# A change to a kernel

A Trainium2 kernel in Tile. Each change is traced through the code before it is run; then its result is given, and at the end why.

## The inputs

From the reference program:

~~~python
D_MODEL = 1024
BATCH = 1
SEQ = 128
DEPTH = 2
DEC_BATCH = 1
DEC_SEQ = 512
PAST_LEN = 128
GRID_W = 64
N_DIRS = 2
D_A = D_MODEL // 4
RW_HEAD = 64
H_A = D_A // RW_HEAD
LORA_W = 64
LORA_A = 64
LORA_G = 128
D_B = D_MODEL // 2
DIFF_DH = 64
H_B = D_B // (2 * DIFF_DH)
D_C = D_MODEL // 4
HY_ORDER = 2
HY_DIRS = 2
HY_BANDS = 16
HY_EMB = 1 + 2 * HY_BANDS
HY_FFN = 64
HY_TARGET = 1e-2
HY_SHORT_PCT = 0.3
HY_LONG_PCT = 1.5
D_FF = 4 * D_MODEL
ROPE_BASE = 10000.0
Q_BLOCK = 128
RMS_EPS = 1e-6
GN_EPS = 64e-5
COL_SIZES = (3 * D_A, 2 * LORA_W, 2 * LORA_A, LORA_G, D_B, D_B, D_B, 3 * D_C)
IN_COLS = sum(COL_SIZES)
kernel_name = 'hybrid_rwkv7_diffattn_hyena_dit_step'
_first_inputs = setup_inputs
_narrow_inputs = setup_inputs
~~~

The reference program's inputs, by name, type and shape:

~~~text
x_prompt: float32 [1, 128, 1024]
x_sample: float32 [1, 512, 1024]
state_rwkv: float32 [1, 2, 2, 4, 64, 64]
cache_k: float32 [1, 2, 128, 4, 2, 64]
cache_v: float32 [1, 2, 128, 4, 128]
c: float32 [1, 1024]
c_ctx: float32 [1024]
w_mod: float32 [2, 1024, 6144]
b_mod: float32 [2, 6144]
g_mix_pre: float32 [2, 1024]
g_mix_post: float32 [2, 1024]
g_ffn_pre: float32 [2, 1024]
g_ffn_post: float32 [2, 1024]
w_in: float32 [2, 1024, 3456]
rwkv_conv: float32 [2, 3, 768]
rwkv_w0: float32 [2, 2, 256]
rwkv_w2: float32 [2, 2, 64, 256]
rwkv_a0: float32 [2, 2, 256]
rwkv_a2: float32 [2, 2, 64, 256]
rwkv_g2: float32 [2, 128, 256]
rwkv_kk: float32 [2, 256]
rwkv_ka: float32 [2, 256]
rwkv_rk: float32 [2, 4, 64]
rwkv_ln_w: float32 [2, 256]
rwkv_ln_b: float32 [2, 256]
diff_lq1: float32 [2, 64]
diff_lk1: float32 [2, 64]
diff_lq2: float32 [2, 64]
diff_lk2: float32 [2, 64]
diff_subln: float32 [2, 128]
hy_conv_w: float32 [2, 3, 768]
hy_conv_b: float32 [2, 768]
hy_w1: float32 [2, 33, 64]
hy_b1: float32 [2, 64]
hy_freq: float32 [2, 64]
hy_w2: float32 [2, 64, 64]
hy_b2: float32 [2, 64]
hy_w3: float32 [2, 64, 1024]
hy_decay: float32 [2, 256]
hy_bias: float32 [2, 2, 256]
w_out: float32 [2, 1024, 1024]
w_ff1: float32 [2, 1024, 4096]
w_ff2: float32 [2, 4096, 1024]
~~~

## The kernel

This version passes the check below. Parts that the changes do not touch are left out, as marked.

~~~python
import math
from contextlib import ExitStack
import numpy as np
import concourse.bass as bass
import concourse.tile as tile
from concourse import mybir
F32 = mybir.dt.float32
F32R = mybir.dt.float32r
F16 = mybir.dt.float16
AF = mybir.ActivationFunctionType
ALU = mybir.AluOpType
AX = mybir.AxisListType
PSUM = bass.MemoryType.PSUM
P = 128
NL = 2
TL = 512
TC = 128
T = TL + TC
NT = T // P
D = 1024
KD = D // P
CW = math.exp(-0.5)
MAGIC = 1.5 * 2.0 ** 23
TWO_PI_HI = 6.28125
TWO_PI_LO = 2.0 * math.pi - 6.28125
V_GMP, V_GFP, V_RCONV, V_W0, V_A0, V_KK, V_KA, V_RK, V_LNW, V_LNB = 0, 8, 16, 34, 38, 42, 44, 46, 48, 50
V_HCONV, V_HCB, V_HBIAS, V_SUBLN, V_B1, V_FREQ, V_B2 = 52, 70, 76, 80, 81, 82, 83
NV = 84
def _round12(x):
    m, e = np.frexp(np.asarray(x, np.float64))
    return np.ldexp(np.rint(m * 4096.0) / 4096.0, e)
def _hl(c):
    h = _round12(c)
    return h.astype(np.float32), _round12(c - h).astype(np.float32)
def _consts():
# ... lines 36 to 59 left out
    cs = np.stack([np.tile(np.cos(ang), (2, 1)), np.tile(np.sin(ang) * sgn, (2, 1))], 1)
# ... lines 61 to 82 left out
    def pack(ms):
        out = []
        for m in ms:
            h, l = _hl(m)
            for q in (h, l):
                out.append(q.reshape(-1, P, q.shape[1]).transpose(1, 0, 2).reshape(P, -1))
        return np.ascontiguousarray(np.stack(out, 1).reshape(P, -1))
# ... lines 90 to 94 left out
class Net:
    def __init__(self, ctx, tc, I, O, dbg=None, nl=NL):
        self.ctx, self.tc, self.nc, self.I, self.O = ctx, tc, tc.nc, I, O
        self.dbg = dbg or {}
        self.nl = nl
        self.n = 0
        self.rr = self.nff = 0
    def psum(self, c, **kw):
        for nm, n in kw.items():
            self.n += 1
            setattr(self, nm, c.enter_context(self.tc.tile_pool(name=f"{nm}_{self.n}", bufs=n, space=PSUM,
                                                                reuse_waits="tile")))
    def sb(self, c, name, bufs, side=None):
        self.n += 1
        kw = {} if side is None else {"side": side}
        return c.enter_context(self.tc.tile_pool(name=f"{name}_{self.n}", bufs=bufs, reuse_waits="tile", **kw))
    def t(self, pool, shape, dt=F32, tag=None, nm=None, bufs=None):
        self.n += 1
        nm = nm or tag
        kw = {} if bufs is None else {"bufs": bufs}
        return pool.tile(shape, dt, name=f"{nm}_{self.n}", tag=tag, **kw)
    def split(self, h, l, src, he="v", le="v"):
        self.copy(he, h, src)
        eng = {"v": self.nc.vector, "g": self.nc.gpsimd}[le]
        eng.tensor_tensor(out=l, in0=src, in1=h.bitcast(F32), op=ALU.subtract)
    def copy(self, e, out, in_):
        if e == "a":
            self.nc.scalar.copy(out, in_)
        elif e == "v":
            self.nc.vector.tensor_copy(out, in_)
        else:
            self.nc.gpsimd.tensor_copy(out, in_)
    def pairA(self, dt, nm):
        x = self.t(self.pA, [P, 2, T], dt, "A", nm)
        return x[:, 0], x[:, 1]
    def pb2(self, nm="b2"):
        return self.t(self.b2, [P, 2, 512], F32, "b2", nm)
    def phz(self, nm="hz"):
        return self.t(self.hz, [P, 2, 512], F32, "hz", nm)
    def pb1(self, nm="b1"):
        return self.t(self.b1, [P, 512], F32, "b1", nm)
    def pc1(self, nm="c1"):
        return self.t(self.c1, [P, 512], F32, "c1", nm)
    def tr(self, out, in_):
        self.nc.tensor.transpose(out, in_, self.ident)
    def mm3(self, out, a, b, first, last):
        nc = self.nc
        nc.tensor.matmul(out, a[0], b[0], start=first, stop=False)
        nc.tensor.matmul(out, a[0], b[1], start=False, stop=False)
        nc.tensor.matmul(out, a[1], b[0], start=False, stop=last)
    def hl_tiles(self, pool):
        if pool is None:
            return self.t(self.pwh, [P, 1024], F32R, "wh"), self.t(self.pwl, [P, 1024], F32R, "wl")
        return tuple(self.t(pool, [P, 1024], F32R, tg) for tg in ("sh", "sl"))
    def load_w(self, src, pool=None, he=None):
        nc = self.nc
        r = self.t(self.pwr, [P, 1024], F32, "wr")
        nc.sync.dma_start(r, src)
        h, l = self.hl_tiles(pool)
        self.rr += 1
        self.split(h, l, r, he=he or ("a" if self.rr % 2 else "v"), le="g" if self.rr % 3 == 0 else "v")
        return h, l
    def col(self, i, n=1, p0=0, p1=P):
        return self.vec[p0:p1, i:i + n]
    def setup(self):
        nc, tc, ctx, I = self.nc, self.tc, self.ctx, self.I
        ep = lambda *a, **k: ctx.enter_context(tc.tile_pool(*a, **k))
# ... lines 162 to 168 left out
        def cload(name, shape, dt=F32):
            x = self.t(pc, shape, dt, name)
            (nc.sync if dt == F32 else nc.gpsimd).dma_start(x, I["k_" + name])
            return x
# ... lines 173 to 196 left out
        nc, I = self.nc, self.I
# ... lines 198 to 208 left out
        nlam = self.t(pl, [P, 1], F32, "nlam")
# ... lines 210 to 222 left out
    def mod_bias(self, l, g, pool):
        bm = self.mt(pool, "mbias")
        self.nc.gpsimd.memset(bm, 0.0)
        for j in range(4):
            self.nc.sync.dma_start(bm[32 * j:32 * j + 2], self.I["bmod"][l, g, j])
        return bm
    def mod_group(self, l, g, pool, res):
        nc, I = self.nc, self.I
        bm = None
        ps = self.t(self.pm, [P, 512], F32, self.pmtag, "psmod")
# ... lines 233 to 259 left out
    def mt(self, pool, nm):
        return self.t(pool, [P, 512 if pool is self.pn else T], F32, "S", nm)[:, :512]
    def mod_cols(self, rows):
        ps = self.t(self.pm, [P, 512], F32, self.pmtag, "pscol")
        for q in range(4):
            self.tr(ps[:, q * P:(q + 1) * P], rows[:, q * P:(q + 1) * P])
        v = ps.rearrange("p (q j c) -> p j q c", q=4, j=4)
        return lambda j: lambda a: v[:, j + a, :, 0:2]
    def mod_scale(self, ps, gi, nm, vec):
        g = self.t(self.pl, [P, KD, 2], F32, nm)
        for a in range(2):
            gain = vec[:, gi + 4 * a:gi + 4 * a + 4].unsqueeze(2).to_broadcast([P, 4, 2])
            self.nc.vector.scalar_tensor_tensor(out=g[:, 4 * a:4 * a + 4], in0=ps(a), scalar=1.0, in1=gain,
                                                op0=ALU.add, op1=ALU.mult)
        return g
    def mod_shift(self, ps, nm):
        s = self.t(self.pl, [P, KD, 2], F32, nm)
        for a in range(2):
            self.nc.vector.tensor_copy(s[:, 4 * a:4 * a + 4], ps(a))
        return s
    def mod_rows(self, rows, js):
        d = self.t(self.pd, [2, 1024], F32, f"grow{self.n}")
        for a, j in enumerate(js):
            self.nc.sync.dma_start(d[:, a * 512:a * 512 + 512], rows[32 * j:32 * j + 2])
        return d
    def mod_gate(self, d, pool):
        out = []
        for c in range(2):
            g = self.t(pool, [P, 1024], F32, f"gate{c}", bufs=1)
            self.nc.sync.dma_start(g, d[c:c + 1].partition_broadcast(P))
            out.append(g.rearrange("p (a b) -> p a b", a=2))
        return out
    def mods(self, l, pool):
        rs = []
        yield from self.mod_group(l, 0, pool, rs)
        cols = self.mod_cols(rs[0])
        self.S1 = self.mod_shift(cols(0), "S1")
        self.G1 = self.mod_scale(cols(2), V_GMP, "G1", self.vecs[l])
        yield
# ... lines 299 to 311 left out
    def rstd(self, pool, ss, n, eps, shape, nm="rstd"):
        r = self.t(pool, shape, F32, nm + "m")
        self.nc.gpsimd.tensor_scalar(out=r, in0=ss, scalar1=1.0 / n, scalar2=eps, op0=ALU.mult, op1=ALU.add)
        o = self.t(pool, shape, F32, nm)
        self.last_rstd = self.nc.gpsimd.tensor_tensor(
            out=o, in0=r, in1=self.mhalf[:shape[0]].to_broadcast(shape), op=ALU.pow).ins
        return o
    def denseA(self, src, act, apart=False, he=None):
        h, l = self.load_w(src, he=he)
        ps = self.pb2("psA")
        def mm(k, i, a, b, hf):
            self.nc.tensor.matmul(ps[:, hf, :320], (h, l)[a][:, k * P:(k + 1) * P],
                                  act[b][k][:, hf * 320:hf * 320 + 320],
                                  start=k == 0 and i == 0, stop=k == KD - 1 and i == 2)
        parts = ((0, 0, 0), (1, 0, 1), (2, 1, 0))
# ... lines 327 to 331 left out
        else:
            for k in range(KD):
                for p in parts:
                    for hf in range(2):
                        mm(k, *p, hf)
        return ps[:, :, :320]
    def denseB(self, pss, srcs, act, order=None, need=None, he=None):
        n = len(srcs)
        order = order or range(n)
        for q, i in enumerate(order):
            for k in (2 * i, 2 * i + 1) if need else ():
                need(k)
            w = self.load_w(srcs[i], he=he)
            for j in range(NT):
                self.pairs(pss[j], w, act, i, j, q == 0, q == n - 1)
    def pairs(self, ps, w, act, i, j, first, last):
        for kk in range(2):
            k = 2 * i + kk
            a = (act[0][k][:, j * P:(j + 1) * P], act[1][k][:, j * P:(j + 1) * P])
            b = (w[0][:, kk * 512:kk * 512 + 512], w[1][:, kk * 512:kk * 512 + 512])
            self.mm3(ps, a, b, first and kk == 0, last and kk == 1)
    def five(self):
        return [self.pc1("psB") for _ in range(NT)]
    def dense_apart(self, ws, act):
        n = len(ws)
        for j in range(NT):
            ps = self.pc1("psD")
            for i in range(n):
                self.pairs(ps, ws[i], act, i, j, i == 0, i == n - 1)
            yield j, ps
    def ff_load(self, sa, px):
        w = {"raw": self.t(self.pwr, [P, 1024], F32, "wr", "ffa")}
        self.nc.sync.dma_start(w["raw"], sa)
        self.ff_split(w, w["raw"], ("B11", "B21"), px)
        return w
    def ff_split(self, w, x, nm, px):
        h, l = self.hl_tiles(None if self.nff % 2 else px)
        self.nff += 1
        self.split(h, l, x, "a", "v")
        for i, n in enumerate(nm):
            w[n] = (h[:, i * 512:i * 512 + 512], l[:, i * 512:i * 512 + 512])
    def ff_load_rest(self, w, sb, px):
# ... lines 374 to 377 left out
        t4 = self.t(px, [P, 512], F32, "x4r", bufs=1)
        lo, hi = slice(0, 512), slice(512, 1024)
        sub = lambda o, x, y: nc.gpsimd.tensor_tensor(out=o, in0=x, in1=y, op=ALU.subtract)
        sub(t[:, hi], b[:, hi], b[:, lo])
# ... lines 382 to 389 left out
    def ff_prod(self, w, a):
        ps = self.pc1("psF")[:, :320]
        for i in range(4):
            self.mm3(ps, [x[:, i * P:i * P + P] for x in w], a[i], i == 0, i == 3)
        return ps
# ... lines 395 to 412 left out
    def ff_square(self, r, out):
        for i, (h, l) in enumerate(out):
            x = r[:, i].rearrange("p a t -> p (a t)")
            self.nc.vector.scalar_tensor_tensor(out=x, in0=x, scalar=0.0, in1=x, op0=ALU.max, op1=ALU.mult)
            self.split(h, l, x, "a", "v")
# ... lines 418 to 421 left out
        add = lambda o, a, b, e=nc.vector, op=ALU.add: e.tensor_tensor(out=o, in0=a, in1=b, op=op)
# ... lines 423 to 432 left out
    def ff_first(self, ys):
        A = {"A11": [], "A12": []}
        for y in ys:
            x = self.t(self.pA, [P, 2, 2, 320], F32R, "A", "ffA")
            self.split(x[:, 0], x[:, 1], y[:, :, :320], "a", "v")
            for b in range(2):
                A[("A11", "A12")[b]].append((x[:, 0, b], x[:, 1, b]))
        return A
# ... lines 441 to 472 left out
    def conv(self, u, w0, step, out, bias=None):
        nc = self.nc
        wm, wc, wp = (self.col(w0 + j * step) for j in range(3))
        if bias is None:
            nc.scalar.activation(out, u, AF.Copy, scale=wc)
        else:
            nc.scalar.activation(out, u, AF.Identity, scale=wc, bias=bias)
        for a, b in ((0, TL), (TL, T)):
            nc.vector.scalar_tensor_tensor(out=out[:, a + 1:b], in0=u[:, a:b - 1], scalar=wm, in1=out[:, a + 1:b],
                                           op0=ALU.mult, op1=ALU.add)
            nc.vector.scalar_tensor_tensor(out=out[:, a:b - 1], in0=u[:, a + 1:b], scalar=wp, in1=out[:, a:b - 1],
                                           op0=ALU.mult, op1=ALU.add)
    def h2(self, x):
        return x.rearrange("p (h n) -> p h n", h=2)
    def mm640(self, lhsT, rhs, parts=P):
        ps = self.phz("ps640")
        pairs = lhsT if isinstance(lhsT, list) else [(lhsT, rhs)]
        for hf in range(2):
            for i, (a, b) in enumerate(pairs):
                self.nc.tensor.matmul(ps[:parts, hf, :320], a, b[:, hf * 320:hf * 320 + 320],
                                      start=i == 0, stop=i == len(pairs) - 1)
        return ps[:parts, :, :320]
    def headscale(self, pool, sq, n, eps, fn):
        nc = self.nc
        ps = self.pb1("pshs")
        for j in range(NT):
            nc.tensor.matmul(ps[:, 2 * j:2 * j + 2], sq[:, j * P:(j + 1) * P], self.hsum, start=True, stop=True)
        m = self.t(pool, [P, 2 * NT], F32, "hsm")
        nc.vector.tensor_scalar(out=m, in0=ps[:, :2 * NT], scalar1=1.0 / n, scalar2=eps, op0=ALU.mult, op1=ALU.add)
        r = self.t(pool, [P, 2 * NT], F32, "hsr")
        nc.gpsimd.tensor_tensor(out=r, in0=m, in1=self.mhalf.to_broadcast([P, 2 * NT]), op=ALU.pow)
        rb = sq
        nc.vector.tensor_copy(rb.rearrange("p (j f) -> p j f", f=64), r.unsqueeze(2).to_broadcast([P, 2 * NT, 64]))
        yield
        for a, b in ((0, 384), (384, T)):
            ps = self.pb1("pshb")
            for j in range(a, b, P):
                self.tr(ps[:, j - a:j - a + P], rb[:, j:j + P])
            fn(slice(a, b), ps[:, :b - a])
            yield
    def attention(self, l, pool, head, fill):
        units = []
        stages = (self.at_scores, self.at_values, self.at_out)
        todo = [(h, j) for h in range(4) for j in range(NT)]
        nxt = head
        for n in range(len(todo) + 2):
            if n < len(todo):
                h, j = todo[n]
                if j == 0:
                    head = nxt
                    self.at_v(l, h, head)
                    head["yb"] = self.t(pool, [P, T], F32, "yb", bufs=1)
                if j == 2 and h < 3:
                    nxt = self.at_head(l, h + 1)
                units.append({"j": j, "h": h, "head": head})
            for k, f in enumerate(stages):
                if 0 <= n - k < len(todo):
                    f(units[n - k], pool)
            if n >= 16:
                next(fill, None)
        for _ in fill:
            pass
    def at_tile(self, nm):
        return self.t(self.pA, [P, 2, T], F32, "A", nm)
    def at_head(self, l, h):
        nc, I = self.nc, self.I
        rot = [(i + 16) % 32 for i in range(32)]
        kr = self.at_tile("kr").rearrange("p a t -> p (a t)")
        vq = self.at_tile("vq").rearrange("p a t -> p (a t)")
        nc.sync.dma_start(kr[:, TL:T], I["cache_kT"][l, h])
        nc.sync.dma_start(kr[:, T:T + TC], self.Qd[4 + h][:, TL:])
        nc.sync.dma_start(kr[:, T + TC:T + 2 * TC], self.Qd[h][:, TL:])
        q = vq[:, 768:]
        for isq in range(2):
            u, sh = (self.t(self.pS, [P, T], F32, "S", nm)[:, :TL] for nm in ("ql", "rsh"))
            nc.sync.dma_start(u, self.Qd[h if isq else 4 + h][:, :TL])
            nc.vector.stream_shuffle(sh, u, rot)
            nc.gpsimd.tensor_tensor(out=sh, in0=sh, in1=self.rope[:, 1], op=ALU.mult)
            nc.vector.tensor_tensor(out=u, in0=u, in1=self.rope[:, 0], op=ALU.mult)
            nc.vector.tensor_tensor(out=q if isq else kr[:, :TL], in0=u, in1=sh, op=ALU.add)
        return {"kr": kr, "vq": vq}
    def at_v(self, l, h, head):
        vt = head["vq"][:, :(NT + 1) * P].rearrange("p (j t) -> p j t", t=P)
        hs = slice(h * P, (h + 1) * P)
        self.nc.sync.dma_start(vt[:, :NT], self.Vd[:, :, hs])
        self.nc.sync.dma_start(vt[:, NT], self.I["cache_v"][l][:, hs])
        head["vt"] = vt
    def at_scores(self, u, pool):
        nc, H, j = self.nc, u["head"], u["j"]
        lat = j < 4
        nk = u["nk"] = T if lat else TC
        pm = []
        s = self.t(pool, [P, 2], F32, "asum")
        for m in range(2):
            r = slice(64 * m, 64 * m + 64)
            q = H["vq"][r, 768 + j * P:768 + (j + 1) * P] if lat else H["kr"][r, T + TC:T + 2 * TC]
            ps = self.t(self.pss, [P, 1024], F32, "pss")
            for a, b, o in ((0, TL, 0), (TL, T, TL)) if lat else ((T, T + TC, 0),):
                nc.tensor.matmul(ps[:, o:o + b - a], q, H["kr"][r, a:b], start=True, stop=True)
            mn = self.t(pool, [P, 1], F32, "amin")
            nc.vector.tensor_reduce(out=mn, in_=ps[:, :nk], axis=AX.X, op=ALU.min)
            pe = self.t((self.pwh, self.pwl)[m], [P, 1024], F32, ("wh", "wl")[m], "pexp")[:, :T]
            nc.scalar.activation(pe[:, :nk], ps[:, :nk], AF.Exp, bias=mn, scale=-1.0, accum_out=s[:, m:m + 1])
            pm.append(pe)
        rc = self.t(pool, [P, 1], F32, "arec")
        nc.vector.reciprocal(rc, s[:, 1:2])
        cf = self.t(pool, [P, 1], F32, "acf")
        nc.gpsimd.tensor_scalar(out=cf, in0=s[:, 0:1], scalar1=rc, scalar2=self.nlam, op0=ALU.mult, op1=ALU.mult)
        e0 = u["e0"] = self.t(pool, [P, 1], F32, "ae0", bufs=4)
        nc.gpsimd.tensor_tensor(out=e0, in0=s[:, 0:1], in1=s[:, 0:1], op=ALU.mult)
        w = u["w"] = pm[0]
        nc.vector.scalar_tensor_tensor(out=w[:, :nk], in0=pm[1][:, :nk], scalar=cf, in1=w[:, :nk],
                                       op0=ALU.mult, op1=ALU.add)
    def at_values(self, u, pool):
        nc, w, nk, j = self.nc, u["w"], u["nk"], u["j"]
        wt = self.t(self.pwr, [P, 1024], F32, "wr", "awt")[:, :T]
        for i0 in range(0, nk, TL):
            w_ = min(TL, nk - i0)
            pst = self.pb1("pst")
            for i in range(w_ // P):
                self.tr(pst[:, i * P:(i + 1) * P], w[:, i0 + i * P:i0 + (i + 1) * P])
            self.copy("a" if i0 or j % 2 else "v", wt[:, i0:i0 + w_], pst[:, :w_])
        pso = self.t(self.pso, [P, 512], F32, "pso")[:, :P]
        for i in range(nk // P):
            v = u["head"]["vt"][:, (i if i < 4 else NT) if j < 4 else 4]
            nc.tensor.matmul(pso, wt[:, i * P:(i + 1) * P], v, start=i == 0, stop=i == nk // P - 1)
        o = u["o"] = self.t(pool, [P, P], F32, "ao")
        nc.scalar.copy(o, pso)
    def at_out(self, u, pool):
        nc, o, j, yb = self.nc, u["o"], u["j"], u["head"]["yb"]
        on = self.t(pool, [P, P], F32, "aon")
        ss = self.t(pool, [P, 1], F32, "ass")
        nc.scalar.activation(on, o, AF.Square, accum_out=ss)
        sm = self.t(pool, [P, 1], F32, "asm")
        nc.gpsimd.tensor_scalar(out=sm, in0=u["e0"], scalar1=128e-6, scalar2=ss, op0=ALU.mult, op1=ALU.add)
        r = self.t(pool, [P, 1], F32, "ars")
        nc.gpsimd.tensor_tensor(out=r, in0=sm, in1=self.mhalf, op=ALU.pow)
        nc.gpsimd.tensor_scalar(out=on, in0=o, scalar1=r, scalar2=None, op0=ALU.mult)
        psy = self.t(self.pst, [P, 512], F32, "pst", "psy")[:, :P]
        self.tr(psy, on)
        nc.scalar.activation(yb[:, j * P:(j + 1) * P], psy, AF.Copy, scale=self.slw)
        if j == NT - 1:
            nc.sync.dma_start(self.Yd[2 + u["h"]], yb)
    def emit_mix(self, pool, mix, k):
        if k < 2:
            x = self.rw[k]["mix"]
            mix[0][k], mix[1][k] = x[:, 0], x[:, 1]
            return
        y = self.t(self.pwr, [P, 1024], F32, "wr", "ym")[:, :T]
        self.nc.sync.dma_start(y, self.Yd[k])
        x = self.t(pool, [P, 2, T], F32R, "M", bufs=6)
        self.split(x[:, 0], x[:, 1], y, "a", "g" if k % 3 == 2 else "v")
        mix[0][k], mix[1][k] = x[:, 0], x[:, 1]
        if "mix" in self.dbg:
            self.nc.sync.dma_start(self.dbg["mix"][k], y)
    @staticmethod
    def weave(*gens, back=None):
        gens = list(gens)
        while gens:
            for g in list(gens):
                try:
                    next(g)
                except StopIteration:
                    gens.remove(g)
            if back is not None:
                next(back, None)
    @staticmethod
    def mesh(*gens):
        gens = list(gens)
        while gens:
            for g in list(gens):
                try:
                    next(g)
                    yield
                except StopIteration:
                    gens.remove(g)
    @staticmethod
    def chain(*gens):
        for g in gens:
            yield from g
    def rw_operands(self, l, ur, pool, tmp):
        nc, I = self.nc, self.I
# ... lines 655 to 670 left out
        S = lambda nm: self.t(ptmp, [P, T], F32, "S", nm)
        self.rw = [{"ug": ug, "g2": g2} for _ in range(2)]
        def pair(nm):
            self.npair += 1
            if self.npair > 10:
                return self.t(self.pA, [P, 2, T], F32, "A", nm)
            return self.t(self.pA2, [P, 2, T], F32, "A2", nm)
        def start(p):
            w = self.rw[p]
            r, k, v = (ur[2 * i + p] for i in range(3))
            s = S("ksq")
            nc.scalar.activation(s, k, AF.Square, scale=self.col(V_KK + p))
            kk = S("kk")
            vt = self.t(pk, [P, T], F32, "vt")
            w.update(r=r, k=k, v=v, kk=kk, kds=self.t(pk, [P, T], F32, "bon"),
                     vt=vt.rearrange("p (j t) -> p j t", j=NT), s=[None] * 2, done=set())
            yield from self.headscale(psm, s, 0.25, 4e-12, lambda sl, bc: nc.vector.scalar_tensor_tensor(
                out=kk[:, sl], in0=k[:, sl], scalar=self.col(V_KK + p), in1=bc, op0=ALU.mult, op1=ALU.mult))
            yield from self.tokmajor(vt, v)
        def prep(p):
            return [self.rw_prep(l, p, d, self.rw[p], uw, ua, w2, a2, smask, S, pair, prw, psm) for d in range(2)]
        def tail(p):
            w = self.rw[p]
            toks = [pair("tok") for _ in range(2)]
            for d, tok in enumerate(toks):
                w["s"][d]["tok"] = tok.rearrange("p q (j t) -> p q j t", j=NT)
                for q in range(2):
                    yield from self.tokmajor(tok[:, q], w["s"][d]["BK"][:, q].rearrange("p j t -> p (j t)"))
            kds = w["bon"] = w["kds"]
            nc.vector.scalar_tensor_tensor(out=kds, in0=w["r"], scalar=self.col(V_RK + p), in1=kds,
                                           op0=ALU.mult, op1=ALU.mult)
            yield from self.each640([(self.bones, kds)], lambda sl, ps: nc.vector.tensor_tensor(
                out=kds[:, sl], in0=w["v"][:, sl], in1=ps, op=ALU.mult))
# ... lines 704 to 707 left out
    def rw_begin(self, pool, pG):
        nc = self.nc
        self.bp = [self.t(pool, [P, 2, 2, P], F32, f"bp{i}", bufs=1) for i in range(2)]
        for x in self.bp:
            nc.gpsimd.memset(x, 0.0)
        self.nbp = self.ng = 0
        def groups(p):
            ss = self.rw[p]["s"]
            g = [{"ent": [(ss[d], j) for j in ss[d]["order"][a:a + 2]]} for a in (0, 2) for d in range(2)]
            return g + [{"ent": [(ss[0], 4), (ss[1], 4)]}]
        self.gs = [groups(0), groups(1)]
        self.inv = [self.rw_inverse(G, pG, pool, i) for i, G in enumerate(self.gs[0] + self.gs[1])]
        for g in self.inv[:2]:
            for _ in range(2):
                next(g)
                yield
    def rw_scan(self, l, pool, pG, fin, back):
        nc = self.nc
        def one_dir(p, Gs, d):
            for G, idx in ((Gs[d], (0, 1)), (Gs[2 + d], (0, 1)), (Gs[4], (d,))):
                while "tf" not in G:
                    yield
                yield from self.rw_states(l, p, G, idx, w_[p]["vt"], w_[p]["y5"], w_[p]["done"], pool)
            ready[p] += 1
        def finish_when(p):
            while ready[p] < 2:
                yield
            yield from finish(p)
        def inv_at(g, tick):
            for _ in range(tick):
                yield
            yield from g
# ... lines 740 to 767 left out
    def each640(self, pairs, fn):
        for hf in range(2):
            sl = slice(hf * 320, hf * 320 + 320)
            ps = self.pb1("ps640")[:, :320]
            for i, (a, b) in enumerate(pairs):
                self.nc.tensor.matmul(ps, a, b[:, sl], start=i == 0, stop=i == len(pairs) - 1)
            fn(sl, ps)
            yield
    def rw_prep(self, l, p, d, w, tw, ua, w2, a2, smask, S, pair, pool, psm):
        nc, I = self.nc, self.I
        r, k, kk, kds = w["r"], w["k"], w["kk"], w["kds"]
        fs = slice(p * P, (p + 1) * P)
        v5 = lambda x: x.rearrange("p (j t) -> p j t", j=NT)
        ds_ = slice(64 * d, 64 * d + 64)
        sw, aa = S("sw"), S("aa")
        nc.scalar.activation(self.h2(sw), self.mm640(w2[ds_, fs], tw[ds_]), AF.Tanh, scale=0.5,
# ... lines 784 to 789 left out
        L = S("L")
        sm = smask[:, d].rearrange("p j t -> p (j t)")
        rev = slice(None) if d == 0 else slice(None, None, -1)
        nc.vector.tensor_tensor_scan(out=L[:, rev], data0=sm[:, rev], data1=sw[:, rev], initial=0.0,
                                     op0=ALU.mult, op1=ALU.add)
        mid, end = (63, 127) if d == 0 else (64, 0)
        yield
        pmid = self.t(pool, [P, NT], F32, "pmid", bufs=4)
        nc.scalar.activation(pmid, v5(L)[:, :, mid], AF.Exp, scale=-CW)
        lm = self.t(psm, [P, NT], F32, "lmid")
        nc.vector.tensor_copy(lm, v5(L)[:, :, mid])
        Lc = L
        nc.vector.tensor_tensor(out=v5(L), in0=v5(L), in1=lm.unsqueeze(2).to_broadcast([P, NT, P]), op=ALU.subtract)
        nc.gpsimd.tensor_tensor(out=sw, in0=Lc, in1=sw, op=ALU.subtract)
        yield
        ZR = pair("ZR")
        Z, R = ZR[:, 0], ZR[:, 1]
# ... lines 807 to 815 left out
        BK = pair("BK")
# ... lines 817 to 837 left out
    def tokmajor(self, out, src):
        for a, b in ((0, 384), (384, T)):
            ps = self.pb1("pstr")
            for j in range(a, b, P):
                self.tr(ps[:, j - a:j - a + P], src[:, j:j + P])
            self.nc.scalar.copy(out[:, a:b], ps[:, :b - a])
            yield
    def bank4(self, pool, tag):
        return self.t(pool, [P, 512], F32, tag).rearrange("p (u t) -> p u t", u=4)
    def rw_inverse(self, G, pG, pool, ci):
# ... lines 848 to 874 left out
        H = lambda nm, bufs, dt=F16: self.t(pG, [P, 4, P], dt, nm, bufs=bufs)
# ... lines 876 to 884 left out
        ps = self.bank4(self.px, "px")
# ... lines 886 to 909 left out
        ps = self.bank4(self.px, "px")
# ... lines 911 to 914 left out
        ps = self.bank4(self.px, "px")
# ... lines 916 to 920 left out
    def rw_states(self, l, p, G, idx, vt, yacc, done, pool):
        nc, O = self.nc, self.O
        gb, gk, tf = G["gb"], G["gk"], G["tf"]
        for i in idx:
# ... lines 925 to 935 left out
            X = self.t(pool, [P, P], F32, "sX")
# ... lines 937 to 941 left out
            SA = self.t(pool, [P, P], F32, "sA")
# ... lines 943 to 979 left out
    def sinp(self, pool, out, x, shape):
        nc = self.nc
        q = self.t(pool, shape, F32, "hs", "hq")
        nc.vector.tensor_scalar(out=q, in0=x, scalar1=1.0 / (2.0 * math.pi), scalar2=MAGIC, op0=ALU.mult, op1=ALU.add)
        nc.vector.tensor_scalar(out=q, in0=q, scalar1=-MAGIC, scalar2=None, op0=ALU.add)
        nc.vector.scalar_tensor_tensor(out=x, in0=q, scalar=-TWO_PI_HI, in1=x, op0=ALU.mult, op1=ALU.add)
        nc.vector.scalar_tensor_tensor(out=x, in0=q, scalar=-TWO_PI_LO, in1=x, op0=ALU.mult, op1=ALU.add)
        nc.vector.tensor_scalar(out=x, in0=x, scalar1=3.14159250, scalar2=-3.14159250, op0=ALU.min, op1=ALU.max)
        nc.scalar.activation(out, x, AF.Sin)
    def filter_loads(self, tp, setup, between):
        nc, I = self.nc, self.I
# ... lines 991 to 1039 left out
    def filter_spectra(self, l, f, tp):
# ... lines 1041 to 1043 left out
        for o in range(2):
# ... lines 1045 to 1077 left out
            for cs in range(2):
                sp = [(x[:, cs], y[:, cs]) for x, y in spl]
                F = self.t(tp, [P, 2, 512], F32, "hF", bufs=1)
# ... lines 1081 to 1103 left out
    def cload(self, pool, shape, src, tag, bufs):
        x = self.t(pool, shape, F32R, tag, bufs=bufs)
        self.nc.gpsimd.dma_start(x, src)
        return x
    def hyena_consts(self, pool):
        f = [self.cload(pool, [P, 1024], self.I["k_dftf"][:, i * 1024:(i + 1) * 1024], f"dftf{i}", 1) for i in range(4)]
        f = [x.rearrange("p (q k c) -> p q k c", q=2, k=2) for x in f]
        self.dftf = {(par, cs): f[2 * par + cs] for par in range(2) for cs in range(2)}
        c = self.cload(pool, [P, 1024], self.I["k_dftc"], "dftc", 1)
        self.dftc = c.rearrange("p (s q c) -> p s q c", s=4, q=2)
    def dft_piece(self, pool, src, par, cs):
        i = par * 2 + cs
        x = self.cload(pool, [P, 1024], self.I[src][:, i * 1024:(i + 1) * 1024], "dft", 4)
        return x.rearrange("p (q k c) -> p q k c", q=2, k=2)
    def long_conv(self, l, o, z, gate, pool, last=False):
        nc = self.nc
        nrm = self.nrm[l]
        H = lambda dt, nm: self.t(pool, [P, 512], dt, "H", nm, bufs=13)
        c2 = lambda x: x.rearrange("p (a c) -> p a c", c=256)
        F = []
# ... lines 1124 to 1143 left out
        Z = []
# ... lines 1145 to 1161 left out
        ps = self.pb1("psz")
# ... lines 1163 to 1166 left out
        def cmul(zr, zi, fr, fi, w):
            t1, t2, t3 = (c2(H(F32, "cm"))[:, :w] for _ in range(3))
            nc.vector.tensor_tensor(out=t1, in0=zr, in1=fr, op=ALU.mult)
            nc.gpsimd.tensor_tensor(out=t2, in0=zi, in1=fi, op=ALU.mult)
            nc.vector.tensor_tensor(out=t1, in0=t1, in1=t2, op=ALU.subtract)
            nc.vector.tensor_tensor(out=t3, in0=zr, in1=fi, op=ALU.mult)
            nc.gpsimd.tensor_tensor(out=zi, in0=zi, in1=fr, op=ALU.mult)
            nc.vector.tensor_tensor(out=t3, in0=t3, in1=zi, op=ALU.add)
            return t1, t3
# ... lines 1176 to 1179 left out
        for par in range(2):
            for cs in range(2):
# ... lines 1182 to 1186 left out
                fold[par, cs] = (h, lo)
        cf = []
        for y in yc:
            h, lo = c2(H(F32R, "ch"))[:, :1], c2(H(F32R, "cl"))[:, :1]
            self.split(h, lo, y, "a", "g")
            cf.append((h[:, 0], lo[:, 0]))
        im = {(par, cs): self.dft_piece(pool, "k_dfti", par, cs) for par in range(2) for cs in range(2)}
        outs = []
        for ct in range(2):
            cs_ = slice(ct * P, (ct + 1) * P)
            ps = c2(self.pb1("psz"))
            for par in range(2):
                for cs in range(2):
                    h, lo = fold[par, cs]
                    m = im[par, cs]
                    for ft_ in range(2):
                        self.mm3(ps[:, par], (h[:, ft_, cs_], lo[:, ft_, cs_]), (m[:, 0, ft_], m[:, 1, ft_]),
                                 cs == 0 and ft_ == 0, cs == 1 and ft_ == 1)
            pc_ = self.pb1("psz")
            for cs in range(2):
                self.mm3(pc_[:, :TC], (cf[cs][0][:, cs_], cf[cs][1][:, cs_]),
                         (self.dftc[:, 2 + cs, 0], self.dftc[:, 2 + cs, 1]), cs == 0, cs == 1)
            cv = self.t(pool, [P, T], F32, "hz", bufs=3)
            nc.scalar.activation(cv, z[ct], AF.Copy, scale=self.col(V_HBIAS + 2 * o + ct))
            cc = o * 2 + ct
            cl = cv[:, :TL].rearrange("p (t r) -> p r t", r=2)
            nc.vector.scalar_tensor_tensor(out=cl, in0=ps, scalar=nrm[:, cc:cc + 1], in1=cl, op0=ALU.mult, op1=ALU.add)
            nc.vector.scalar_tensor_tensor(out=cv[:, TL:], in0=pc_[:, :TC], scalar=nrm[:, 4 + cc:5 + cc],
                                           in1=cv[:, TL:], op0=ALU.mult, op1=ALU.add)
            y = cv
            nc.vector.tensor_tensor(out=y, in0=gate[ct], in1=cv, op=ALU.mult)
            outs.append(y)
        return outs
    def hyena(self, l, x, pool):
        c = self.cload(pool, [P, 1024], self.I["k_dftc"], "dftc", 1)
        self.dftc = c.rearrange("p (s q c) -> p s q c", s=4, q=2)
        z1 = self.long_conv(l, 0, x[4:6], x[0:2], pool)
        z2 = self.long_conv(l, 1, z1, x[2:4], pool, True)
        for ct in range(2):
            self.nc.sync.dma_start(self.Yd[6 + ct], z2[ct])
    def postnorm(self, halves, x, gate, pool):
        nc = self.nc
        ss = self.t(pool, [P, 2], F32, "pss")
        ts = [self.t(pool, [P, 512], F32, "ptmp") for _ in range(2)]
        for i in range(2):
# ... lines 1232 to 1239 left out
    def norm_tok(self, x, out, pool, junk=None):
        nc = self.nc
        ss = self.t(pool, [P, 1], F32, "ss")
        kw = {} if junk is None else {"saturate": False}
        nc.scalar.activation(out if junk is None else junk, x, AF.Square, accum_out=ss, **kw)
        r = self.rstd(pool, ss, D, 1e-6, [P, 1])
        nc.scalar.activation(out, x, AF.Copy, scale=r)
    def act_tiles(self):
        x = [self.t(self.pA, [P, 2, T], F32R, "A", f"act{k}") for k in range(KD)]
        return [y[:, 0] for y in x], [y[:, 1] for y in x]
    def norm_raw(self, xn, j0, j1, G, S, ys):
        nc = self.nc
        a, b = j0 * P, j1 * P
        for i in range(4):
            for q in range(2):
                k = i + 4 * q
                y = ys[i][:, q]
                ps = self.pb1("pstr")
                for j in range(j0, j1):
                    self.tr(ps[:, j * P - a:j * P - a + P], xn[j][:, k * P:(k + 1) * P])
                c = int(j0 == 4)
                if c and q or not c and i % 2:
                    nc.vector.tensor_scalar(out=y[:, a:b], in0=ps[:, :b - a], scalar1=G[:, k, c:c + 1],
                                            scalar2=S[:, k, c:c + 1], op0=ALU.mult, op1=ALU.add)
# ... lines 1264 to 1266 left out
    def norm_feat(self, xn, j0, j1, G, S, act, pool, two=False):
# ... lines 1268 to 1270 left out
        for k in range(KD):
            ps = self.pb2("pstr")[:, 0] if two else self.pb1("pstr")
            for j in range(j0, j1):
                self.tr(ps[:, j * P - a:j * P - a + P], xn[j][:, k * P:(k + 1) * P])
            y = self.t(pool, [P, 384], F32, "hT", bufs=3) if two else self.t(pool, [P, 2, T], F32, "ym", "hT")[:, 0]
            m = min(b, TL) - a
            nc.scalar.activation(y[:, :m], ps[:, :m], AF.Identity, scale=G[:, k, 0:1], bias=S[:, k, 0:1])
            if b > TL:
                nc.vector.tensor_scalar(out=y[:, m:w], in0=ps[:, m:w], scalar1=G[:, k, 1:2], scalar2=S[:, k, 1:2],
                                        op0=ALU.mult, op1=ALU.add)
            self.split(act[0][k][:, a:b], act[1][k][:, a:b], y[:, :w], "a" if k % 2 else "v", "g" if k % 4 == 0 else "v")
    def prologue(self, xsrc, setup):
        nc = self.nc
        with ExitStack() as c:
            self.psum(c, b2=2, hz=1)
            ph = self.sb(c, "hf", 2, "right")
            pn = self.pn = self.sb(c, "n", 2)
            px = self.sb(c, "nx", 5)
            self.pm, self.pmtag = self.b2, "b2"
            mods = self.mods(0, pn)
            nets = self.filter_loads(ph, setup, mods)
            xn = []
            def tokens(j):
                x = self.t(px, [P, D], F32, "xl")
                nc.sync.dma_start(x, xsrc[j])
                self.norm_tok(x, x, pn, self.t(px, [P, D], mybir.dt.float8e4, "xj", bufs=1))
                xn.append(x)
# ... lines 1298 to 1304 left out
            act = self.act_tiles()
            self.norm_feat(xn, 0, 3, self.G1, self.S1, act, pn, True)
            self.norm_feat(xn, 3, 5, self.G1, self.S1, act, pn, True)
            with self.tc.issue_after(self.last_rstd):
                self.hyena_consts(ph)
# ... lines 1310 to 1316 left out
    def column(self, l, i, act, out, apart=False, scale=1.0, he=None):
        ps = self.denseA(self.I["w_in"][l, i], act, apart, he)
        self.nc.scalar.activation(self.h2(out), ps, AF.Copy, scale=scale)
        if "u" in self.dbg:
            self.nc.sync.dma_start(self.dbg["u"][i], out)
# ... lines 1322 to 1341 left out
    def qkv_columns(self, l, act, pv):
        nc, I, O = self.nc, self.I, self.O
        for h in range(4):
            for i in (4 + h, h):
                u = self.t(self.pS, [P, T], F32, "S")
                self.column(l, i, act, u, scale=-0.125 if i < 4 else 1.0, he="a")
                nc.sync.dma_start(self.Qd[i], u)
                if i >= 4:
                    nc.sync.dma_start(O["ck"][l, i - 4], u[:, TL:])
                yield
        self.rope = self.t(self.pS, [P, 2, TL], F32, "rope", bufs=1)
        nc.sync.dma_start(self.rope, I["k_rope"].rearrange("p (a b) -> p a b", a=2))
        self.head0 = self.at_head(l, 0)
        x, y = self.pb2("psB"), self.pb2("psB")
        pss = [x[:, 0], x[:, 1], y[:, 0], y[:, 1], self.phz("psB1")[:, 0]]
        self.denseB(pss, [I["w_v"][l, i] for i in range(4)], act, he="a")
        for j in range(NT):
            v = self.t(pv, [P, T], F32, "S", "vs")[:, :512]
            self.copy("v" if j % 2 else "a", v, pss[j])
            nc.sync.dma_start(self.Vd[:, j], v)
            if j == 4:
                nc.sync.dma_start(O["cv"][l], v)
        yield
    def layer(self, l, act, xsrc, xdst):
        nc, tc, I, O = self.nc, self.tc, self.I, self.O
        self.vec = self.vecs[l]
        last = l == self.nl - 1
        self.nlam, self.slw, self.omka, self.hb, self.hka = self.sm[l]
        dram = lambda nm, shape: self.t(self.pd, shape, F32, f"{nm}{l}")
        self.Yd = [dram(f"mix{i}_", [P, T]) for i in range(KD)]
        self.Qd = [dram(f"qk{i}_", [P, T]) for i in range(8)]
        x1d = dram("x1_", [NT, P, D])
        self.Vd = dram("v_", [P, NT, 512])
        late = []
        cR, c = ExitStack(), ExitStack()
        self.pS = self.sb(c, "q", 4, "right")
        pR = self.sb(cR, "ur", 9, "right")
        with ExitStack() as c1:
            self.psum(c1, b2=2, hz=1)
            with ExitStack() as ch:
                ur = self.hyena_rwkv_columns(l, act, pR, self.sb(ch, "hx", 1), ch)
            self.pA2 = self.sb(c, "ra", 10)
            prw = self.sb(c, "rw", 2)
            pk = self.sb(c, "rk", 2)
            ptmp, psm = self.sb(cR, "rt", 7, "right"), self.sb(cR, "rv", 2, "right")
            cols = self.qkv_columns(l, act, ptmp)
            next(cols)
            for n, _ in enumerate(self.rw_operands(l, ur, (pk, prw), (ptmp, psm))):
                if n % 5 == 4:
                    next(cols, None)
            for _ in cols:
                pass
            head0 = self.head0
        cR.close()
        prs, prg = self.sb(c, "rs", 2, "right"), self.sb(c, "rg", 2, "right")
        with ExitStack() as ca:
            self.psum(ca, pss=2, pst=1, pso=1)
            self.attention(l, self.sb(ca, "at", 2), head0, self.rw_begin(prs, prg))
        with c:
            self.psum(c, px=3, pq=2, pm=1)
            self.pmtag = "pm"
            self.rw_scan(l, prs, prg, self.sb(c, "rf", 1), self.mods_late(l, self.pS, late))
        d1, S2, G2, d2 = late
        with ExitStack() as c0:
            self.psum(c0, c1=6)
            pacc = self.sb(c0, "acc", 1, "right")
            acc = [self.t(pacc, [P, D], F32, f"acc{j}") for j in range(NT)]
            pm = self.sb(c0, "nm", 2, "right")
            pwx = self.sb(c0, "wx", 2, "right")
            with ExitStack() as c:
                pM = self.sb(c, "M", 1)
                pw = self.sb(c, "w4", 2)
                px = self.sb(c, "x", 3)
                gate = self.mod_gate(d1, px)
                mix = [[None] * KD, [None] * KD]
                pss = self.five()
                self.denseB(pss, [I["w_out"][l, 0, i] for i in range(4)], mix, (1, 2, 3, 0),
                            lambda k: self.emit_mix(pM, mix, k))
                for j in range(NT):
                    self.copy("a", acc[j][:, :512], pss[j])
                ws = [self.load_w(I["w_out"][l, 1, i], pw if i < 2 else None) for i in range(4)]
                for j, ps in self.dense_apart(ws, mix):
                    x = self.t(px, [P, D], F32, "x")
                    nc.sync.dma_start(x, xsrc[j])
                    self.postnorm([acc[j][:, :512], ps], x, gate[j == 4], pm)
                    nc.sync.dma_start(x1d[j], x)
                    if "x1" in self.dbg:
                        nc.sync.dma_start(self.dbg["x1"][j], x)
                    self.norm_tok(x, acc[j], pm)
                    if j == 2:
                        ys = [self.t(self.pA, [P, 2, T], F32, "A", "yr") if i < 2 else
                              self.t(pm, [P, 2, T], F32, "ym", "yr") for i in range(4)]
                        self.norm_raw(acc, 0, 3, G2, S2, ys)
                        A = self.ff_first(ys)
            last_norm = self.last_rstd
            cx = ExitStack()
            pax = self.sb(cx, "Ax", 6, "right")
            pf = self.sb(c0, "f", 8)
            wsrc = lambda p: (I["w_ff1"][l, 2 * p], I["w_ff1"][l, 2 * p + 1])
            fresh = lambda: [self.t(pf, [P, 2, T], F32R, "f") for _ in range(2)]
            parts = lambda fs: [(x[:, 0], x[:, 1]) for x in fs]
            for ch in range(4):
                f = []
# ... lines 1445 to 1455 left out
                for p in range(len(f), 4):
# ... lines 1457 to 1462 left out
                    else:
                        self.ff_load_rest(w, wsrc(q)[1], pwx)
                    self.ff_pair(w, A, pm, parts(f[p]))
                fs = [x for y in f for x in y]
                fh, fl = [x[:, 0] for x in fs], [x[:, 1] for x in fs]
# ... lines 1468 to 1471 left out
                for hf in range(2):
                    src = [I["w_ff2"][l, ch, hf, i] for i in range(4)]
                    hs = slice(hf * 512, hf * 512 + 512)
                    if ch < 3 or hf == 0:
                        pss = self.five()
                        self.denseB(pss, src, (fh, fl))
                        for j in range(NT):
                            if ch == 0:
                                self.copy("a", acc[j][:, hs], pss[j])
                            else:
                                nc.vector.tensor_tensor(out=acc[j][:, hs], in0=pss[j], in1=acc[j][:, hs], op=ALU.add)
            if not last:
                act = self.act_tiles()
            ws = [self.load_w(x, pwx if i < 2 else px) for i, x in enumerate(src)]
            for j, ps in self.dense_apart(ws, (fh, fl)):
# ... lines 1487 to 1489 left out
                nc.vector.tensor_tensor(out=a, in0=ps, in1=a, op=ALU.add)
                self.postnorm([acc[j][:, :512], a], x, gate[j == 4], pm)
                nc.sync.dma_start(xdst[j], x)
                if not last:
                    self.norm_tok(x, acc[j], pm)
                    if j == 2:
                        self.norm_feat(acc, 0, 3, self.G1, self.S1, act, pm)
            if not last:
                self.norm_feat(acc, 3, 5, self.G1, self.S1, act, pm)
        return act
    def run(self):
        setup = self.setup()
        next(setup)
        x0 = self.I["x"]
        xs = [x0] + [self.t(self.pd, [NT, P, D], F32, f"x2_{l}") for l in range(self.nl - 1)] + [self.O["y"]]
        self.Fd = [self.t(self.pd, [2, 2, P, 1280], F32, f"spec{l}") for l in range(self.nl)]
        act = self.prologue(x0, setup)
        for l in range(self.nl):
            act = self.layer(l, act, xs[l], xs[l + 1])
_COLS_A = list(range(1152, 2176)) + list(range(0, 1152)) + list(range(2688, 3456))
def _arrays(inp):
    A = np.ascontiguousarray
# ... lines 1512 to 1527 left out
    def cols(x):
        return x.reshape(NL, -1, P).transpose(0, 2, 1)
    def pad(x):
        return np.concatenate([x, np.zeros_like(x)], 1)[:, :, None]
# ... lines 1532 to 1543 left out
    r["stT"] = A(g["state_rwkv"][0].transpose(0, 1, 2, 4, 3)).reshape(NL, 2, 2, P, 64)
    r["cache_kT"] = A(g["cache_k"][0].transpose(0, 2, 3, 4, 1)).reshape(NL, 4, P, P)
    r["cache_v"] = A(g["cache_v"][0].reshape(NL, P, 512))
    for k in ("hy_w1", "hy_w2", "hy_w3"):
# ... lines 1548 to 1551 left out
_OUTS = {"y": (NT, P, D), "stT": (NL, 2, 2, P, 64), "ck": (NL, 4, P, P), "cv": (NL, P, 512)}
def _results(o):
    y = o["y"].reshape(T, D)
    st = o["stT"].reshape(NL, 2, 4, 64, 64).transpose(0, 1, 2, 4, 3)[None]
    ck = o["ck"].reshape(NL, 4, 2, 64, P).transpose(0, 4, 1, 2, 3)[None]
    cv = o["cv"].reshape(NL, P, 4, P)[None]
    A = np.ascontiguousarray
    return A(y[None, TL:]), A(y[None, :TL]), A(st), A(ck), A(cv)
def kernel(**inputs):
    import concourse.bacc as bacc
    from concourse.bass_utils import run_bass_kernel_spmd
    arrays = _arrays(inputs)
    nc = bacc.Bacc("TRN2", target_bir_lowering=False, num_devices=1)
    I = {k: nc.dram_tensor(f"in_{k}_dram", v.shape, mybir.dt.from_np(v.dtype), kind="ExternalInput").ap()
         for k, v in arrays.items()}
    O = {k: nc.dram_tensor(f"out_{k}_dram", s, F32, kind="ExternalOutput").ap() for k, s in _OUTS.items()}
    with tile.TileContext(nc, schedule_with_timeline_sim=True) as tc, ExitStack() as ctx:
        Net(ctx, tc, I, O).run()
    r = run_bass_kernel_spmd(nc, [{f"in_{k}_dram": v for k, v in arrays.items()}], core_ids=[0])
    return _results({k: r.results[0][f"out_{k}_dram"] for k in _OUTS})
~~~

## The check

Each version is built for the chip and then run in the instruction-level simulator with its race detector on. The run must end, and the outputs must be finite and agree with the reference within bounds. A version can fail by a data race, a semaphore race, a deadlock, NaN or inf, wrong values, a read of memory that it has not written, or a refusal by the build. The simulator fills memory that was never written with NaN and refuses most reads of bytes that still belong to an earlier tile. Tile gives a tile its slot at its first write; tiles of one tag take their slots in the order in which the code first writes them, while other ready work may be reordered; a deadlock over slots is found when the kernel is built.

## Change 1, to the kernel above

~~~diff
--- before.py
+++ after.py
@@ -539,9 +539,13 @@
         rot = [(i + 16) % 32 for i in range(32)]
         kr = self.at_tile("kr").rearrange("p a t -> p (a t)")
         vq = self.at_tile("vq").rearrange("p a t -> p (a t)")
-        nc.sync.dma_start(kr[:, TL:T], I["cache_kT"][l, h])
-        nc.sync.dma_start(kr[:, T:T + TC], self.Qd[4 + h][:, TL:])
-        nc.sync.dma_start(kr[:, T + TC:T + 2 * TC], self.Qd[h][:, TL:])
+        nc.gpsimd.memset(kr[64:, TL:TL + TC], 0.0)
+        nc.gpsimd.memset(kr[:64, TL + TC:TL + 2 * TC], 0.0)
+        for m in range(2):
+            r = slice(64 * m, 64 * m + 64)
+            nc.sync.dma_start(kr[r, TL + m * TC:TL + (m + 1) * TC], I["cache_kT"][l, h, r])
+        nc.sync.dma_start(kr[:, 768:896], self.Qd[4 + h][:, TL:])
+        nc.sync.dma_start(kr[:, 896:1024], self.Qd[h][:, TL:])
         q = vq[:, 768:]
         for isq in range(2):
             u, sh = (self.t(self.pS, [P, T], F32, "S", nm)[:, :TL] for nm in ("ql", "rsh"))
@@ -563,12 +567,24 @@
         nk = u["nk"] = T if lat else TC
         pm = []
         s = self.t(pool, [P, 2], F32, "asum")
+        both = self.t(self.pss, [P, 1536], F32, "pss")
+        kr = H["kr"]
+        if lat:
+            q = H["vq"][:, 768 + j * P:768 + (j + 1) * P]
+            pss = [both[:, :T], both[:, 2 * TL - TC:]]
+            for m in range(2):
+                r = slice(64 * m, 64 * m + 64)
+                nc.tensor.matmul(both[:, 1024 * m:1024 * m + TL], q[r], kr[r, :TL], start=True, stop=True)
+            mid = both[:, TL:2 * TL].rearrange("p (a t) -> p a t", a=4)[:, ::3]
+            nc.tensor.matmul(mid, q, kr[:, TL:TL + 2 * TC].rearrange("p (a t) -> p a t", a=2), start=True, stop=True)
+        else:
+            q = kr[:, 896:1024]
+            pss = [both[:, 1024 * m:1024 * m + TC] for m in range(2)]
+            for m in range(2):
+                r = slice(64 * m, 64 * m + 64)
+                nc.tensor.matmul(pss[m], q[r], kr[r, 768:896], start=True, stop=True)
         for m in range(2):
-            r = slice(64 * m, 64 * m + 64)
-            q = H["vq"][r, 768 + j * P:768 + (j + 1) * P] if lat else H["kr"][r, T + TC:T + 2 * TC]
-            ps = self.t(self.pss, [P, 1024], F32, "pss")
-            for a, b, o in ((0, TL, 0), (TL, T, TL)) if lat else ((T, T + TC, 0),):
-                nc.tensor.matmul(ps[:, o:o + b - a], q, H["kr"][r, a:b], start=True, stop=True)
+            ps = pss[m]
             mn = self.t(pool, [P, 1], F32, "amin")
             nc.vector.tensor_reduce(out=mn, in_=ps[:, :nk], axis=AX.X, op=ALU.min)
             pe = self.t((self.pwh, self.pwl)[m], [P, 1024], F32, ("wh", "wl")[m], "pexp")[:, :T]
@@ -577,12 +593,13 @@
         rc = self.t(pool, [P, 1], F32, "arec")
         nc.vector.reciprocal(rc, s[:, 1:2])
         cf = self.t(pool, [P, 1], F32, "acf")
-        nc.gpsimd.tensor_scalar(out=cf, in0=s[:, 0:1], scalar1=rc, scalar2=self.nlam, op0=ALU.mult, op1=ALU.mult)
+        nc.vector.scalar_tensor_tensor(out=cf, in0=s[:, 0:1], scalar=rc, in1=self.nlam, op0=ALU.mult, op1=ALU.mult)
         e0 = u["e0"] = self.t(pool, [P, 1], F32, "ae0", bufs=4)
         nc.gpsimd.tensor_tensor(out=e0, in0=s[:, 0:1], in1=s[:, 0:1], op=ALU.mult)
         w = u["w"] = pm[0]
-        nc.vector.scalar_tensor_tensor(out=w[:, :nk], in0=pm[1][:, :nk], scalar=cf, in1=w[:, :nk],
-                                       op0=ALU.mult, op1=ALU.add)
+        for a, b, o in ((0, TL, TC), (TL, T, 0)) if lat else ((0, nk, 0),):
+            nc.vector.scalar_tensor_tensor(out=w[:, a:b], in0=pm[1][:, o:o + b - a], scalar=cf, in1=w[:, a:b],
+                                           op0=ALU.mult, op1=ALU.add)
     def at_values(self, u, pool):
         nc, w, nk, j = self.nc, u["w"], u["nk"], u["j"]
         wt = self.t(self.pwr, [P, 1024], F32, "wr", "awt")[:, :T]
@@ -592,7 +609,7 @@
             for i in range(w_ // P):
                 self.tr(pst[:, i * P:(i + 1) * P], w[:, i0 + i * P:i0 + (i + 1) * P])
             self.copy("a" if i0 or j % 2 else "v", wt[:, i0:i0 + w_], pst[:, :w_])
-        pso = self.t(self.pso, [P, 512], F32, "pso")[:, :P]
+        pso = self.pb1("pso")[:, :P]
         for i in range(nk // P):
             v = u["head"]["vt"][:, (i if i < 4 else NT) if j < 4 else 4]
             nc.tensor.matmul(pso, wt[:, i * P:(i + 1) * P], v, start=i == 0, stop=i == nk // P - 1)
@@ -608,7 +625,7 @@
         r = self.t(pool, [P, 1], F32, "ars")
         nc.gpsimd.tensor_tensor(out=r, in0=sm, in1=self.mhalf, op=ALU.pow)
         nc.gpsimd.tensor_scalar(out=on, in0=o, scalar1=r, scalar2=None, op0=ALU.mult)
-        psy = self.t(self.pst, [P, 512], F32, "pst", "psy")[:, :P]
+        psy = self.pb1("psy")[:, :P]
         self.tr(psy, on)
         nc.scalar.activation(yb[:, j * P:(j + 1) * P], psy, AF.Copy, scale=self.slw)
         if j == NT - 1:
@@ -1395,7 +1412,7 @@
         cR.close()
         prs, prg = self.sb(c, "rs", 2, "right"), self.sb(c, "rg", 2, "right")
         with ExitStack() as ca:
-            self.psum(ca, pss=2, pst=1, pso=1)
+            self.psum(ca, pss=2)
             self.attention(l, self.sb(ca, "at", 2), head0, self.rw_begin(prs, prg))
         with c:
             self.psum(c, px=3, pq=2, pm=1)
~~~

### Trace

1. Hunks in order.
- Hunk 1, `at_head`: two GpSimd memsets and two half-partition cache DMAs build a block-diagonal region in `kr[:, 512:768]`. Context keys move to 768:896 and context queries to 896:1024.
- Hunk 2, `at_scores`: one PSUM tile `both` [P,1536], tag "pss", replaces two [P,1024] tiles per unit. Two K=64 matmuls and one K=128 matmul with a strided output `mid`.
- Hunk 3: `cf` moves from GpSimd to VectorE, and the combine into `w` splits into column ranges.
- Hunks 4 and 5: `pso` and `psy` come from `pb1`, tag "b1".
- Hunk 6: pools `pst` and `pso` are dropped, `pss=2` stays.

2. Layout of `kr`. The tile is [P,2,640], so 1280 columns flat.
- 0:512 is written by `out=q if isq else kr[:, :TL]` on all partitions.
- 512:640: partitions 0:64 by the DMA with m=0, partitions 64:128 by the first memset.
- 640:768: partitions 64:128 by the DMA with m=1, partitions 0:64 by the second memset.
- 768:896 and 896:1024 come from the two `Qd` DMAs.

Every column read later (0:1024) has a writer, and no two writers overlap. `I["cache_kT"]` has shape (NL,4,P,P), so `[l, h, r]` is [64,128], matching the destination. The memsets start at partitions 64 and 0 in SBUF, which GpSimd reaches.

3. GpSimd neighbours. The instruction after the memsets is `tensor_tensor(out=sh, in0=sh, in1=self.rope[:, 1])`, which touches other tiles. The readers of the zeros are TensorE matmuls, and Tile puts a semaphore on that read after write. The slot's first write is now a memset, in the same code position the first DMA held, so the order of first writes in tag "A" is unchanged.

4. PSUM space. Is the total within 8 banks? `both` is 1536 × 4 = 6144 bytes, 3 banks, and two bufs make 6. Before the change: 2 × 2 + 1 + 1 = 6 banks. The pool `b1` is created in left-out lines of `setup`. It was already live in attention through `pst = self.pb1("pst")`. The total in this scope is 6 + b1 both before and after, so the space closes whatever its size, which is at most 2.

5. Values of the latent scores (j = 0..3).
- m=0 writes `both[:, 0:512]`, bank 0. m=1 writes `both[:, 1024:1536]`, bank 2.
- `mid` takes `both[:, 512:1024]` as four blocks of 128, and `[:, ::3]` keeps blocks 0 and 3: columns 512:640 and 896:1024, both in bank 1, 256 columns in all.
- Moving block 0 is `kr[:, 512:640]`, nonzero on rows 0:64, so it yields q0·cache0. Block 1 yields q1·cache1. The zero rows multiply finite values of `q`.
- `pss[0] = both[:, :640]` is latent then cache. `pss[1] = both[:, 896:]` is 640 wide, cache (0:128) then latent (128:640).

Columns 640:896 are neither written nor read. The min and the `accum_out` sum cover the same set of values as before.

6. Combine. `(0, TL, TC)` adds `pm[1][:, 128:640]` to `w[:, 0:512]`, latent onto latent. `(TL, T, 0)` adds `pm[1][:, 0:128]` to `w[:, 512:640]`, cache onto cache. For j=4, `(0, 128, 0)` is the old operation. The permutation is undone and `at_values` sees its old key order.

7. Context unit (j=4). `q = kr[:, 896:1024]` holds `Qd[h][:, TL:]` and `kr[r, 768:896]` holds `Qd[4+h][:, TL:]`, the same roles as the old 768:896 and 640:768. Outputs go to columns 0:128 (bank 0) and 1024:1152 (bank 2).

8. Row tiles and banks. The Trainium skill, "PSUM — Partial Sum Buffer", states that different row tiles must not write one bank at the same time. Do they here? Row tile 0 (m=0) writes bank 0, row tile 64 (m=1) writes bank 2, and the full-height matmul alone writes bank 1. The factor `1024 * m` keeps the two row tiles apart in both branches. When a slot is reused two units later, Tile holds the new writes behind the earlier readers. Each matmul has `start=True, stop=True` in its own bank, so no written-bits of an open group are cleared.

9. Shared bank 1. `pss[0]` and `pss[1]` both read it: `activation(pe, ps, AF.Exp)` for m=0 on ScalarE reads 512:640, and `tensor_reduce` for m=1 on VectorE reads 896:1024. The same skill page says two engines reading one bank collide, even at disjoint columns. No data dependency links these two instructions. Both views belong to the single tile `both`, and Tile serializes same-bank pairs of two engines within one tensor. The chain is reduce 0, exp 0, reduce 1, exp 1, each ordered by that bank tracking. The single allocation `both = self.t(self.pss, [P, 1536], ...)` is what brings them under it. Reads spanning two banks (640 columns) are legal: the Trainium skill, "Advanced Engine Details and Errata", says trn2 reads several banks in one instruction.

10. Tag "b1" and deadlock. Per loop trip n the code order is `at_scores(n)`, `at_values(n-1)`, `at_out(n-2)`. At n=2: `pst` (i0=0), copy, `pst` (i0=512), copy, `pso`, `nc.scalar.copy(o, pso)`, `psy`, activation. Each tile's last reader comes before the next b1 allocation and needs nothing later. `pso` accumulates over `wt` and `vt` in SBUF and needs no second b1 slot while open. At n=20 there are no scores, and at n=21 only `psy` remains. From n=16 `next(fill)` runs `rw_inverse`, partly left out; its printed lines use `self.px`, and it runs between whole stages, when no attention b1 tile is waiting on later code. Even one slot would not form a cycle.

11. Removed pools. `self.pst` and `self.pso` have no remaining use in the printed lines. With `pss`, unit n waits for exp 1 of unit n-2, which is earlier in program order on every engine and depends only on `pwh`/`pwl` slots, allocated as before.

12. `cf`. `(s0 * rc) * nlam` is the same product. All operands are [P,1] fp32 in SBUF starting at partition 0, so both tensor inputs start in the same quadrant. Its VectorE neighbours are `reciprocal(rc, ...)` before and the combine after. Both are same-engine reads after writes of a per-partition scalar, for which Tile emits the waits from its access history. The writer of `nlam` lies in left-out lines; its shape `[P, 1]` is printed.

13. Strided matmul output. `mid` is [128,2,128] with a block step of 384 elements, inside one bank and within the 512-column limit. The moving operand is [128,2,128] fp32 and the stationary is [128,128]. The PSUM rules describe strided outputs as setting bits only on the columns addressed, so the form is one the hardware executes.

14. Weighing. Values, initialisation, space and slot order all close on printed lines. The riskiest new access is the ScalarE and VectorE read pair on bank 1, closed by the single tile `both`. Second is a possible refusal of the strided `mid` output by the builder, which no printed rule supports. The version is forecast to pass.

Verdict before the run: it passes the check (chance of passing: 82 in 100).

### Result

The version passed the check. It also gave the right result on a Trainium2 chip.

## Why change 1 passed

A near version failed with a data race:

~~~text
PsumBankConflict: PSUM bank conflict (core 0): PE WRITE(pss_742_3671) and the earlier PE WRITE(pss_742_3671) both use PSUM bank 1, partitions 0-31, and nothing orders them: the earlier instruction is PE instruction #1927 and engine PE is only synchronized with PE instructions through #1922. PSUM collision: two Tensor Engine matmuls from different row tiles (stationary operands at SBUF partitions 0 and 64, tiling mode 64x128) write the same PSUM bank quadrant (partitions 0-127 and 0-127) without ordering. The PE array runs different row tiles of one tiling mode concurrently; on trn2 this is NRT error 1004 (PSUM_COLLISION) at 4 or more fp32 columns per matmul and silently wrong sums at 1-2 col [cut]
~~~

From that version to this one (the hunks that bear on the fault; one other is left out):

~~~diff
--- before.py
+++ after.py
@@ -540,7 +540,11 @@
         kr = self.at_tile("kr").rearrange("p a t -> p (a t)")
         vq = self.at_tile("vq").rearrange("p a t -> p (a t)")
-        nc.sync.dma_start(kr[:, TL:T], I["cache_kT"][l, h])
-        nc.sync.dma_start(kr[:, T:T + TC], self.Qd[4 + h][:, TL:])
-        nc.sync.dma_start(kr[:, T + TC:T + 2 * TC], self.Qd[h][:, TL:])
+        nc.gpsimd.memset(kr[64:, TL:TL + TC], 0.0)
+        nc.gpsimd.memset(kr[:64, TL + TC:TL + 2 * TC], 0.0)
+        for m in range(2):
+            r = slice(64 * m, 64 * m + 64)
+            nc.sync.dma_start(kr[r, TL + m * TC:TL + (m + 1) * TC], I["cache_kT"][l, h, r])
+        nc.sync.dma_start(kr[:, 768:896], self.Qd[4 + h][:, TL:])
+        nc.sync.dma_start(kr[:, 896:1024], self.Qd[h][:, TL:])
         q = vq[:, 768:]
         for isq in range(2):
@@ -565,17 +569,19 @@
         s = self.t(pool, [P, 2], F32, "asum")
         both = self.t(self.pss, [P, 1536], F32, "pss")
-        pss = [both[:, 0:T], both[:, 1536 - T:]]
+        kr = H["kr"]
         if lat:
             q = H["vq"][:, 768 + j * P:768 + (j + 1) * P]
-            parts = ((0, 0, TL), (1, T - TL, T), (0, TL, T), (1, 0, T - TL))
+            pss = [both[:, :T], both[:, 2 * TL - TC:]]
+            for m in range(2):
+                r = slice(64 * m, 64 * m + 64)
+                nc.tensor.matmul(both[:, 1024 * m:1024 * m + TL], q[r], kr[r, :TL], start=True, stop=True)
+            mid = both[:, TL:2 * TL].rearrange("p (a t) -> p a t", a=4)[:, ::3]
+            nc.tensor.matmul(mid, q, kr[:, TL:TL + 2 * TC].rearrange("p (a t) -> p a t", a=2), start=True, stop=True)
         else:
-            q = H["kr"][:, T + TC:T + 2 * TC]
-            parts = ((0, 0, TC), (1, T - TC, T))
-        for m, a, b in parts:
-            r = slice(64 * m, 64 * m + 64)
-            k = H["kr"][r, a:b] if lat else H["kr"][r, T:T + TC]
-            nc.tensor.matmul(pss[m][:, a:b], q[r], k, start=True, stop=True)
-        if not lat:
-            pss = [pss[0][:, :TC], pss[1][:, T - TC:]]
+            q = kr[:, 896:1024]
+            pss = [both[:, 1024 * m:1024 * m + TC] for m in range(2)]
+            for m in range(2):
+                r = slice(64 * m, 64 * m + 64)
+                nc.tensor.matmul(pss[m], q[r], kr[r, 768:896], start=True, stop=True)
         for m in range(2):
             ps = pss[m]
~~~

The weak point is bank 1 of `both` (columns 512:1024), which holds scores of both halves. The Trainium skill, "PSUM — Partial Sum Buffer", gives the rule: matmuls from different row tiles must not write one bank at the same time, and queue order does not separate them. The message states the same rule and status 1004.

In the near version `pss[1] = both[:, 1536 - T:]` starts at column 896. Part `(0, TL, T)` writes columns 512:640 with `q[r]` at partition 0. Part `(1, 0, T - TL)` writes 896:1024 with `q[r]` at partition 64. These are the only writes to bank 1 within a unit, and no other bank of the tile is written from both start partitions, so they are the pair reported on `pss_742_3671`, with #1927 the first.

Here the two K=64 matmuls write `both[:, 1024 * m:1024 * m + TL]`, banks 0 and 2. Bank 1 has one writer, `nc.tensor.matmul(mid, q, ...)`, over all 128 rows. The two memsets and the half-partition DMAs make `kr[:, 512:768]` block-diagonal, so block 0 gives half 0's cache scores and block 1 gives half 1's. The kernel before the change was protected differently, with one `[P, 1024]` PSUM tile per `m`.

ScalarE and VectorE both read bank 1 within one tile. The race detector reported nothing, and the chip run gave the right result.

The trace in hindsight. Step 8 decided it: row tiles in banks 0 and 2, and the full-height matmul alone in bank 1. Step 14 ranked the read pair riskiest, but the near version broke on the row-tile writes.

Step 11 is false in "depends only on `pwh`/`pwl` slots": that activation also reads `mn` (tag "amin") and writes `s` (tag "asum"), both allocated as before.

Step 4 rested on left-out lines for `b1`, step 10 for `rw_inverse` and step 12 for `nlam`. Step 9 assumed that Tile orders the bank 1 reads. So step 14 is false in "all close on printed lines". The pass settles the space, the `b1` slots and the build's acceptance of the strided `mid`. For the ordering of the reads it shows only that nothing was reported.

To carry over. When score tiles of K=64 matmuls are packed into one multi-bank PSUM tile, map each matmul's output columns to banks of 512 fp32 and check that no bank quadrant is written in one tiling mode from two different operand start partitions without ordering between the writes.
